# A change to a kernel

A Trainium2 kernel in raw Bass. Each change is traced through the code before it is run; then its result is given, and at the end why.

## The inputs

From the reference program:

~~~python
D_MODEL = 1024
BATCH = 1
SEQ = 512
DEPTH = 2
HEAD_DIM = 64
N_EVEN = (DEPTH + 1) // 2
N_ODD = DEPTH // 2
NORM_EPS = 1e-6
D_FF = ((8 * D_MODEL // 3 + 255) // 256) * 256
POOL_WINDOWS = (2, 4, 8, 16)
POOL_GROUPS = len(POOL_WINDOWS)
POOL_WIDTH = D_MODEL // 4
POOL_GC = POOL_WIDTH // POOL_GROUPS
ATTN_Q_HEADS = (3 * D_MODEL // 4) // HEAD_DIM
ATTN_KV_HEADS = ATTN_Q_HEADS // 3
GQA_GROUP = ATTN_Q_HEADS // ATTN_KV_HEADS
WINDOW = 128
ATTN_BLOCK = 128
ROPE_THETA = 10000.0
EVEN_IN = POOL_WIDTH + (ATTN_Q_HEADS + 2 * ATTN_KV_HEADS) * HEAD_DIM
EVEN_MIX = POOL_WIDTH + ATTN_Q_HEADS * HEAD_DIM
CONV_CH = D_MODEL // 2
CONV_K = 31
SSM_INNER = D_MODEL
SSM_HEAD_DIM = 64
SSM_HEADS = SSM_INNER // SSM_HEAD_DIM
SSM_GROUPS = 4
SSM_STATE = 128
SSM_CONV = 4
SSM_CHUNK = 128
SSM_XBC = SSM_INNER + 2 * SSM_GROUPS * SSM_STATE
ODD_IN = 2 * CONV_CH + SSM_INNER + SSM_XBC + 2 * SSM_HEADS
ODD_MIX = CONV_CH + SSM_INNER
GRID_W = 64
Q_BLOCK = 128
EPS = 1e-6
def setup_inputs(seed=0):
    out = dict(first_inputs(seed))
    for name, value in second_inputs(seed + 1).items():
        if name != "x":
            out[name + "_2"] = value
    return out
def setup_inputs(seed=0):
    import zlib
    import numpy as np
    out = dict(_drawn_inputs(seed))
    spreads = {}
    factors = {'ev_sink': 8.0,
     'cv_ln_b': 4.383,
     'ssm_conv_b': 2.782,
     'q_norm_g_2': 7.412,
     'k_norm_g_2': 7.501,
     'q_a_norm_g_2': 5.779}
    for name, (base, spread) in spreads.items():
        noise = np.random.default_rng([zlib.crc32(name.encode()), seed]).standard_normal(out[name].shape)
        drawn = base * np.exp(spread * noise) if base else spread * noise
        out[name] = jnp.asarray(drawn.astype(out[name].dtype))
    for name, factor in factors.items():
        out[name] = (out[name] * factor).astype(out[name].dtype)
    return out
~~~

## The kernel

This version passes the check below. Parts that the changes do not touch are left out, as marked.

~~~python
from contextlib import ExitStack
import concourse.bass as bass
import numpy as np
from concourse import mybir
P = 128
S = 512
D = 1024
KD = D // P
F = 2816
NF = F // P
EPS = 1e-6
RING = 6
AHEAD = 5
# ... lines 14 to 23 left out
ACCS = 5
# ... lines 25 to 29 left out
HD = 64
# ... lines 31 to 34 left out
for _i in range(5, 10):
    EVEN_ORDER += [("lin", _i)] + ([("grp", (_i - 7) // 2)] if _i in (7, 9) else []) + [("rot", _i - 1)]
EVEN_ORDER += [("val", 0), ("rot", 9), ("val", 1), ("turn", 0), ("turn", 1)]
CONV_K, CONV_T = 31, 4
SSM_K = 4
# ... lines 40 to 45 stand in the diff
ALU = mybir.AluOpType
ACT = mybir.ActivationFunctionType
# ... lines 48 to 51 left out
        self.blocks = 0
        self.tiles = 0
# ... lines 54 to 59 left out
        self.units = 0
# ... lines 61 to 67 left out
        k.blocks, k.tiles, k.hidden, k.sums, k.squares = self.blocks, self.tiles, self.hidden, self.sums, self.squares
        k.norms, k.xr, k.xn, k.units, k.heads = self.norms, self.xr, self.xn, self.units, self.heads
# ... lines 70 to 74 left out
class Chain:
    def __init__(self, eng, sem):
        self.eng, self.sem, self.n = eng, sem, 0
    def step(self, ins):
        self.n += 1
        ins.then_inc(self.sem, 1)
        return self.n
    def link(self, ins):
        self.eng.wait_ge(self.sem, self.step(ins))
def build(nc, t, stop=99):
    with ExitStack() as ctx:
        def sb(name, shape, dt=F32):
            return ctx.enter_context(nc.sbuf_tensor(name, shape, dt))
        def sem(name):
            return ctx.enter_context(nc.semaphore(name))
        def over(under, *tensors):
            with ExitStack() as same:
# ... lines 92 to 98 stand in the diff
        w_lo = sb("w_lo", [P, RING, 1024], F32R)
        w_hi = sb("w_hi", [P, RING, 1024], F32R)
# ... lines 101 to 105 left out
        sqsum = sb("sqsum", [P, S])
        tmp = sb("tmp", [P, 2, S])
        work = sb("work", [P, KD, S])
        sq = work[:, 6:8, :]
        factor = sqsum[:]
# ... lines 111 to 117 stand in the diff
            ("e_nsink", [P, 6, 2], F32), ("e_mask", [P, 2, P], BF16), ("e_ident", [P, P], BF16),
            ("e_pw", [P, 2, S], F32), ("e_u", [P, 2, S + 16], F32),
            ("e_a", [P, 2, S + 16], F32), ("e_qk", [P, 8, S], F32), ("e_v", [P, 2, S], F32),
            ("m_hi", [P, KD, S], F32R), ("m_lo", [P, KD, S], F32R))
        odd_fixed = [("o_tab", [P, 2 + 2 * P], F32), ("o_small", [P, 234], F32), ("o_a", [32, 2], F32),
                     ("o_r", [32, S], F32), ("o_dt", [P, 4, 32], F32), ("o_nr", [P, 4, 32], F32),
                     ("o_mask", [P, 2, P], BF16), ("identb", [P, P], BF16), ("o_r3", [96, S], BF16), ("o_part", [32, S], BF16),
                     ("o_pick", [96, 32], BF16), ("o_x", [P, KD, S], F32), ("o_b", [P, SG, S], F32),
                     ("o_c", [P, SG, S], F32)]
        o_tab, o_small, o_a, o_r, o_dt, o_nr, o_mask, identb, o_r3, o_part, o_pick, o_x, o_b, o_c, g_hi, g_lo, o_z, o_g, o_cv = over(
            "hh", *odd_fixed, ("g_hi", [P, CONV_T, S], F32R), ("g_lo", [P, CONV_T, S], F32R),
# ... lines 129 to 135 stand in the diff
        b_tab, b_small, c_hi, c_lo, b_qk, b_va, b_rot, _, b_qn, b_qr, b_kn, b_kr, b_vb = over(
            "hh", *tab2, *head2, *mid2, ("b_qn", [P, 4, S], F32), ("b_qr", [P, 2, S], F32), ("b_kn", [P, 4, S], F32),
            ("b_kr", [P, S], F32), ("b_vb", [P, 4, S], F32))
        (ya_hi, ya_lo, b_turned, yb_hi, yb_lo, mm_hi, mm_lo) = over(
            "hh", *[(n + "_", s, d) for n, s, d in tab2], ("ya_hi", [P, 4, S], F32R), ("ya_lo", [P, 4, S], F32R),
            ("b_turned", [P, 2, S], F32), ("yb_hi", [P, 4, S], F32R), ("yb_lo", [P, 4, S], F32R),
            ("mm_hi", [P, KD, S], F32R), ("mm_lo", [P, KD, S], F32R))[2:]
        c_raw = over("hh", *[(n + "__", s, d) for n, s, d in tab2 + head2 + mid2], ("c_raw", [P, QR + KR, S], F32))[-1]
        hh2, hl2, y_b = over("hh", ("hh2", [P, NH, S], F32R), ("hl2", [P, NH, S], F32R), ("y_b", [P, KD, S], F32))
        hh = sb("hh", [P, NF, S], F32R)
        hl = sb("hl", [P, NF, S], F32R)
        with ExitStack() as same:
            scores = [same.enter_context(nc.psum_tensor(f"scores{i}", [P, 2, S], F32)) for i in range(2)]
        bank = [ctx.enter_context(nc.psum_tensor(f"bank{i}", [P, S], F32)) for i in range(8)]
        gains_loaded, x_loaded = sem("gains_loaded"), [sem(f"x_loaded{i}") for i in range(PIECES)]
        pool_made, dve_made = sem("pool_made"), sem("dve_made")
        w_loaded = [sem(f"w_loaded{i}") for i in range(RING)]
        w_rounded, w_rest = sem("w_rounded"), sem("w_rest")
        blocks_done, acc_drained = sem("blocks_done"), sem("acc_drained")
        silu_done, hh_done, hl_done = sem("silu_done"), sem("hh_done"), sem("hl_done")
        y_squared, sum_used = sem("y_squared"), sem("sum_used")
        dve_step = sem("dve_step")
        x_ready, x_squared = sem("x_ready"), sem("x_squared")
        squares_added, c_added = sem("squares_added"), sem("c_added")
        squares_summed, std_ready = sem("squares_summed"), sem("std_ready")
        h_ready = sem("h_ready")
        rstd_ready, spread_ready = sem("rstd_ready"), sem("spread_ready")
        xn_ready, xh_ready, xl_ready = sem("xn_ready"), sem("xh_ready"), sem("xl_ready")
        half_done, x_added = sem("half_done"), sem("x_added")
        stored = sem("stored")
        side_done, raw_copied, rotated = sem("side_done"), sem("raw_copied"), sem("rotated")
        tables_loaded, odd_loaded = sem("tables_loaded"), sem("odd_loaded")
        pooled, pool_rounded, pool_split = sem("pooled"), sem("pool_rounded"), sem("pool_split")
        scores_ready, rowmax_ready, probs_ready = sem("scores_ready"), sem("rowmax_ready"), sem("probs_ready")
        sums_inverted, probs_scaled = sem("sums_inverted"), sem("probs_scaled")
        turned_a, turned_b, copied_a, copied_b = sem("turned_a"), sem("turned_b"), sem("copied_a"), sem("copied_b")
        attended, head_rounded, head_split = sem("attended"), sem("head_rounded"), sem("head_split")
        a_ready, glu_done, xbc_done, z_done = sem("a_ready"), sem("glu_done"), sem("xbc_done"), sem("z_done")
        xbc_convolved, conv_tap, conv_added, conv_product = (
# ... lines 175 to 181 stand in the diff
        gate_ready, merged, merged_rounded, merged_split = (sem(n) for n in ("gate_ready", "merged", "merged_rounded", "merged_split"))
# ... lines 183 to 187 left out
        def drained(n):
            return ACCS + n + 1
        widths = []
        rounded = [0]
        def half(h):
            return slice(h * HALF, (h + 1) * HALF)
        def load(sp, g, src):
            if g >= RING:
                sp.wait_ge(blocks_done, block_done(g - RING))
            sp.dma_start(w_raw[:, g % RING, 0:src.shape[1]], src).then_inc(w_loaded[g % RING], 16)
        def round_to(act, n):
            for g in range(rounded[0], min(n, len(widths))):
                act.wait_ge(w_loaded[g % RING], (g // RING + 1) * 16)
# ... lines 201 to 205 left out
        def rest_block(pool, g):
            slot, width = g % RING, widths[g]
            pool.wait_ge(w_rounded, g + 1)
            for at in range(0, width, PIECE):
                part = slice(at, min(at + PIECE, width))
                ins = pool.tensor_tensor(w_lo[:, slot, part], w_raw[:, slot, part], w_hi[:, slot, part].bitcast(F32), ALU.subtract)
            ins.then_inc(w_rest, 1)
# ... lines 213 to 221 left out
        def sum_squares(pe, src, first, mean=0, to=STAT):
# ... lines 223 to 226 left out
        def spread(pe, c, to=SPREAD):
# ... lines 228 to 231 left out
        def std(act, c, n, source=STAT):
            act.wait_ge(squares_summed, c.squares + n)
            act.activation(stat[:, 0, 0:4], bank[source][:, 0:4], ACT.Sqrt, bias=EPS).then_inc(std_ready, 1)
# ... lines 235 to 238 left out
        def post_sums_pe(pe, e, h):
            pe.wait_ge(sum_used, 2 + e.sums)
            pe.wait_ge(y_squared, e.at("ysq") - 1 + h)
            for n in (2 * h, 2 * h + 1):
                tok = slice(n * P, (n + 1) * P)
                pe.matmul(bank[STAT][:, n:n + 1], sqsum[:, tok], meancol[:, 0:1], start=n == 0, stop=False,
                          skip_group_check=True)
                mm = pe.matmul(bank[STAT][:, n:n + 1], sq[:, 1, tok], meancol[:, 0:1], start=False, stop=True,
                               skip_group_check=True)
# ... lines 248 to 287 left out
        def tail_square_act(act, c, e, h, y=None):
            if y is not None:
                act.wait_ge(acc_drained, drained(e.tiles - 2 + h))
                src = y[:, KD - 1, half(h)]
            else:
                act.wait_ge(*((half_done, e.at("half")) if h == 0 else (blocks_done, block_done(e.blocks - 1))))
# ... lines 294 to 333 left out
        def pre_dve(dve, ch, e, gain, prev):
# ... lines 335 to 349 left out
            for k in range(1, KD):
                ins = dve.tensor_tensor(sqsum[:], work[:, 0, :] if k == 1 else sqsum[:], work[:, k, :], ALU.add)
# ... lines 352 to 444 left out
        def add_squares(pool, c, n=KD):
            for k in range(1, n):
                pool.wait_ge(x_squared, c.at("sq") + k + 1)
                if k >= 2:
                    pool.wait_ge(squares_added, c.at("added") + k - 1)
                pool.tensor_tensor(sqsum[:], sq[:, 0, :] if k == 1 else sqsum[:], sq[:, k % 2, :], ALU.add)\
                    .then_inc(squares_added, 1)
# ... lines 452 to 557 left out
        def stream_sp(sp, g, arr, n, at=None, then=None):
# ... lines 559 to 562 left out
        def stream_pool(pool, g, n):
            for j in range(n):
                rest_block(pool, g + j)
# ... lines 566 to 653 left out
                        ch.link(dve.scalar_tensor_tensor(out=r[:, 2:4], in0=r[:, 0:2], scalar=-u["scale"], in1=u["nsink"],
                                                         op0=ALU.mult, op1=ALU.min))
# ... lines 656 to 660 left out
                        dve.tensor_scalar(r[:, 2:4], r[:, 0:2], -u["scale"], None, ALU.mult).then_inc(rowmax_ready, 1)
# ... lines 662 to 680 left out
        def attend_act(act, c, units, turned):
            n = len(units)
            for s in range(n + BEHIND + 2):
# ... lines 684 to 690 left out
                if s < n:
# ... lines 692 to 698 left out
                    for side in range(2):
                        scale = u["scale"] if u["col"] is None else stat[:, 0, u["col"] + side:u["col"] + side + 1]
                        ins = act.activation(pbuf[:, g % 4, side, 0:u["keys"]], scores[g % 2][:, side, 0:u["keys"]], ACT.Exp,
                                             bias=r[:, 2 + side:3 + side], scale=scale,
# ... lines 703 to 754 left out
        def even_pe(pe, c, e):
# ... lines 756 to 778 left out
            pe.wait_ge(acc_drained, drained(c.tiles + len(EVEN_ORDER) - 1))
# ... lines 780 to 800 left out
        def even_act(act, c):
            g = c.blocks
            for n, (kind, i) in enumerate(EVEN_ORDER):
# ... lines 804 to 807 left out
                if kind == "lin" and i >= 2:
                    act.wait_ge(blocks_done, block_done(g - 1))
                    act.activation(raw[:, i % 4, :], bank[(c.tiles + n) % ACCS][:], ACT.Copy).then_inc(raw_copied, 1)
                if kind == "grp":
                    act.wait_ge(acc_drained, drained(c.tiles + n))
                    act.activation(m_hi[:, i, :], tmp[:, i, :], ACT.Copy).then_inc(pool_rounded, 1)
# ... lines 814 to 817 left out
        def even_dve(dve, ch, c):
# ... lines 819 to 828 left out
            def pools(i):
                dve.wait_ge(acc_drained, drained(c.tiles + 1))
# ... lines 831 to 841 left out
            for n, (kind, i) in enumerate(EVEN_ORDER):
                src = bank[(c.tiles + n) % ACCS][:]
                if kind == "lin" and i < 2:
                    dve.wait_ge(blocks_done, block_done(c.blocks + i))
                    dve.tensor_tensor(e_u[:, i, 8:8 + S], src, factor, ALU.mult).then_inc(acc_drained, 1)
# ... lines 847 to 855 left out
                elif kind == "rot":
# ... lines 857 to 860 left out
                    dve.tensor_tensor(tmp[:, i % 2, :], src, e_tab[:, S:2 * S], ALU.mult).then_inc(acc_drained, 1)
                    dve.wait_ge(acc_drained, drained(c.tiles + n))
                    dve.tensor_tensor(e_qk[:, i - 2, :], e_qk[:, i - 2, :], tmp[:, i % 2, :], ALU.add)\
                       .then_inc(rotated, 1)
                elif kind == "grp":
                    side += 1
                    dve.wait_ge(side_done, side)
                    dve.wait_ge(rotated, sum(k == "rot" for k, _ in EVEN_ORDER[:n]))
                    dve.tensor_scalar(tmp[:, i, :], src, e_small[:, i:i + 1], None, ALU.mult).then_inc(acc_drained, 1)
# ... lines 870 to 877 left out
                else:
                    dve.wait_ge(blocks_done, block_done(c.blocks + 10 + i))
                    dve.tensor_tensor(e_vt[:, i, :], src, factor, ALU.mult).then_inc(acc_drained, 1)
                    if i == 0:
                        constants()
            dve.wait_ge(acc_drained, drained(c.tiles + len(EVEN_ORDER) - 1))
# ... lines 884 to 887 left out
            out_dve(dve, ch, k, 1, c.blocks + 12, y)
# ... lines 889 to 896 stand in the diff
                sp.dma_start(o_tab[:], t["tab_odd"]).then_inc(odd_loaded, 16)
                sp.dma_start(o_small[:], t["od_small"]).then_inc(odd_loaded, 16)
            stream_sp(sp, c.blocks, t["od_in"], ODD_LINS, RING - 1, tables)
            g = c.blocks + ODD_LINS
            for m in range(KD):
# ... lines 902 to 919 stand in the diff
            add_squares(pool, c, CONV_T)
# ... lines 921 to 941 stand in the diff
            c.add("side", 1 + 8)
# ... lines 943 to 946 left out
            c.add("added", CONV_T - 1)
# ... lines 948 to 954 stand in the diff
            for n in range(FIRST, LAST):
                project(pe, k, c.tiles + n, [xs_of(xh, xl, KD)])
            T = c.tiles + LAST
            pe.wait_ge(acc_drained, acc_free(T))
            pe.wait_ge(steps_ready, 1)
            for n in range(4):
                tok = slice(n * P, (n + 1) * P)
                pe.transpose(bank[T % ACCS][:, n * 32:(n + 1) * 32], work[0:32, 2, tok], ident[0:32, 0:32])
                mm = pe.transpose(bank[T % ACCS][:, P + n * 32:P + (n + 1) * 32], o_r[:, tok], ident[0:32, 0:32])
            mm.then_inc(side_done, 1)
            def turn(j):
                pe.wait_ge(acc_drained, acc_free(T + 1 + j))
                pe.wait_ge(xbc_done, 16)
                n, half = j // 2, j % 2
                for q in range(4):
                    mm = pe.transpose(bank[(T + 1 + j) % ACCS][:, q * P:(q + 1) * P],
                                      o_x[:, 4 * half + q, n * P:(n + 1) * P], ident[:])
                mm.then_inc(side_done, 1)
            for j in range(8):
                turn(j)
# ... lines 975 to 1001 stand in the diff
                    head, st = units[s]
                    if s >= 2:
                        pe.wait_ge(exps_ready, s - 1)
                    for d, (lo, hi, mask) in enumerate(((st * P, S, o_mask[:, 0, :]), (0, (st + 1) * P, o_mask[:, 1, :]))):
                        row = d * SH + head
                        out = bank[4 + 2 * (s % 2) + d]
                        pe.matmul(out[:, lo:hi], o_pick[:, row:row + 1].to_broadcast([96, P]), o_r3[:, lo:hi],
                                  start=True, stop=True)
# ... lines 1010 to 1028 stand in the diff
                pe.wait_ge(acc_drained, acc_free(T + m))
            pe.wait_ge(w_rest, B + 4)
            for k4 in range(CONV_T):
                pe.wait_ge(g_split, k4 + 1)
                if k4 == 2:
                    pe.wait_ge(squares_added, k.at("added") + KD - 1)
                    sum_squares(pe, sqsum, True)
                for m in range(2):
                    three(pe, bank[(T + m) % ACCS][:], (B + 2 * m) % RING, k4, g_hi[:, k4, :], g_lo[:, k4, :], k4 == 0, False)
            spread(pe, k)
            for k8 in range(KD):
                pe.wait_ge(xl_ready, c.xn + k8 + 1)
                for m in range(2):
                    b, at = divmod(CONV_T + k8, 8)
                    mm = three(pe, bank[(T + m) % ACCS][:], (B + 2 * m + b) % RING, at, xh[:, k8, :], xl[:, k8, :],
# ... lines 1044 to 1047 left out
            (gh, gl), (yh, yl) = xs_of(g_hi, g_lo, CONV_T), xs_of(xh, xl, 4)
            out_pe(pe, k, e, [(gh + yh, gl + yl), xs_of(xh, xl, 4, 4)], 2)
        def odd_act(act, c):
# ... lines 1051 to 1060 stand in the diff
                    act.activation(work[:, i % 2, :], work[:, i % 2, :], ACT.Sigmoid).then_inc(glu_done, 1)
# ... lines 1062 to 1069 stand in the diff
                elif n > 2 * CONV_T + 16:
                    i = n - 2 * CONV_T - 17
                    act.wait_ge(acc_drained, drained(T + n))
                    act.activation(o_z[:, i, :], o_z[:, i, :], ACT.Silu).then_inc(z_done, 1)
# ... lines 1074 to 1077 left out
            y_k.add("added", CONV_T - 1)
            y_k.add("std", 1)
# ... lines 1080 to 1111 stand in the diff
                    act.wait_ge(g_split, i - 1)
                act.activation(tmp[:, i % 2, :], o_cv[:, i, :], ACT.Silu, bias=o_small[:, LB + i:LB + i + 1],
                               scale=o_small[:, LG + i:LG + i + 1]).then_inc(g_silu, 1)
                act.wait_ge(g_silu, i + 1)
                act.activation(g_hi[:, i, :], tmp[:, i % 2, :], ACT.Copy).then_inc(g_rounded, 1)
            std(act, y_k, 1)
            for j in range(KD):
                act.wait_ge(xn_ready, c.at("xnr") + j + 1)
                act.activation(xh[:, j, :], tmp[:, j % 2, :], ACT.Copy).then_inc(xh_ready, 1)
            k.tiles = T + LAST + 9
            out_act(act, k, 2, B + LAST, o_y, 1)
        def odd_dve(dve, ch, c):
# ... lines 1124 to 1132 left out
            taps = [(i, j) for j in TAPS for i in (0, 1)] + [(2, j) for j in TAPS]
            last = {}
            def tap():
                if not taps:
                    return
# ... lines 1138 to 1144 stand in the diff
                dve.wait_ge(blocks_done, block_done(B + n))
                if n < 2 * CONV_T:
                    i = n // 2
                    dst = work[:, i % 2, :] if n % 2 else o_g[:, i, :]
# ... lines 1149 to 1155 stand in the diff
                if n < 2 * CONV_T + 16:
# ... lines 1157 to 1174 stand in the diff
                            at = ch.step(ins)
# ... lines 1176 to 1182 stand in the diff
                    dve.scalar_tensor_tensor(out=Bq, in0=A, scalar=-1.0, in1=A, op0=ALU.mult, op1=ALU.min)\
                       .then_inc(dt_arg, 1)
# ... lines 1185 to 1191 stand in the diff
                    ch.link(dve.tensor_scalar(C, Bq, 2.0, None, ALU.add))
                    ch.link(dve.reciprocal(C, C))
# ... lines 1194 to 1200 left out
                elif n == 2 * CONV_T + 20:
# ... lines 1202 to 1207 left out
                    dve.scalar_tensor_tensor(out=o_r[:], in0=C, scalar=o_tab[0:32, SIGN:SIGN + 1], in1=Bq,
                                             op0=ALU.mult, op1=ALU.add).then_inc(steps_ready, 1)
                elif n == 2 * CONV_T + 21:
                    dve.wait_ge(steps_ready, 1)
                    ch.link(dve.tensor_copy(o_r3[0:32, :], o_r[:]))
                    ch.link(dve.tensor_tensor(Bq, o_r[:], o_r3[0:32, :], ALU.subtract))
# ... lines 1214 to 1276 stand in the diff
                    dve.tensor_tensor(o_x[:, j, :], o_x[:, j, :], o_z[:, j, :], ALU.mult).then_inc(gated, 1)
            for i in range(CONV_T):
                dve.wait_ge(g_rounded, i + 1)
                dve.tensor_tensor(g_lo[:, i, :], tmp[:, i % 2, :], g_hi[:, i, :].bitcast(F32), ALU.subtract)\
# ... lines 1281 to 1490 left out
        def mix2_act(act, c, layer):
# ... lines 1492 to 1494 left out
            for kind, i in ORDER2:
# ... lines 1496 to 1504 left out
                if kind in ("qk", "cq", "kv"):
# ... lines 1506 to 1509 left out
                    dst = b_qk[:, i, :] if kind == "qk" else c_raw[:, i if kind == "cq" else QR + i, :]
# ... lines 1511 to 1523 left out
            for m in range(KD):
                for q in range(2):
# ... lines 1526 to 1528 left out
                    act.activation(work[:, q, :], work[:, q, :], ACT.Sigmoid,
                                   bias=b_small[:, 8 + KD * q + m:9 + KD * q + m]).then_inc(gate_ready, 1)
# ... lines 1531 to 1536 left out
        def mix2_dve(dve, ch, c):
# ... lines 1538 to 1542 left out
            for kind, i in ORDER2:
                if kind == "add":
                    first, many = (0, QR) if i == CQ else (QR, KR)
                    dve.wait_ge(x_squared, c.at("sq") + first + many)
                    for q in range(first + 1, first + many):
                        ins = dve.tensor_tensor(b_sq(first), b_sq(first), b_sq(q), ALU.add)
# ... lines 1549 to 1601 left out
                elif kind in ("rot", "rotkr", "rotup"):
                    side, rots = side + 1, rots + 1
                    dst, _ = rotated_tile(kind, i)
# ... lines 1605 to 1731 left out
        for kind, _ in PHASES:
# ... lines 1733 to 1745 left out
        def _(sp):
# ... lines 1747 to 1767 left out
        def _(pool):
# ... lines 1769 to 1787 left out
        def _(pe):
# ... lines 1789 to 1809 left out
        def _(act):
# ... lines 1811 to 1838 left out
        def _(dve):
# ... lines 1840 to 1890 left out
def second_table():
    f = np.float32
    row, col = np.repeat(np.arange(S // 64), 64).astype(f), np.tile(np.arange(64), S // 64).astype(f)
    def angles(dim):
        half = dim // 2
# ... lines 1896 to 1901 left out
def lay_out(a):
# ... lines 1903 to 1919 left out
    for g in range(4):
        half = slice(g % 2 * HD, g % 2 * HD + HD)
# ... lines 1922 to 1946 left out
    ins, ups, kvs, gates, outs, smalls, fup, fdown = ([] for _ in range(8))
# ... lines 1948 to 1982 left out
~~~

## The check

Each version is built for the chip and then run in the instruction-level simulator with its race detector on. The run must end, and the outputs must be finite and agree with the reference within bounds. A version can fail by a data race, a semaphore race, a deadlock, NaN or inf, wrong values, a read of memory that it has not written, or a refusal by the build. The simulator fills memory that was never written with NaN and refuses most reads of bytes that still belong to an earlier tile. The race detector takes semaphore waits and drains, with what follows from them, as order. Queue order serves between TensorE's matmuls and transposes, except in the row-tile case below; on another engine it does not order a compute instruction's write after an earlier compute instruction's read, whatever the distance. It also counts as data races, when nothing orders them, two engines on one PSUM bank and 32-partition quadrant, reads included; two matmuls from different row tiles of one tiling mode into one bank and quadrant; and two Pool instructions in which different Q7 cores both read or both write the same 16 partitions, the cores being counted from each operand's start partition. A wait on an engine's compute instruction covers its earlier compute instructions. Most reads of SBUF or PSUM bytes last written under another tensor's name are refused, padding included.

## Change 1, to the kernel above

~~~diff
--- before.py
+++ after.py
@@ -40,6 +40,7 @@
 SH, SG, SN = 16, 4, 128
 ODD_LINS = 2 * CONV_T + 16 + 1 + 8
 LOG_TERMS = 7
+WEIGHTS, SCAN = 6, 3
 QR, KR = 3, 2
 RAWS = 5
 QK = 96
@@ -92,7 +93,7 @@
                 return [same.enter_context(nc.sbuf_tensor(name, shape, dt)) for name, shape, dt in tensors]
         x = sb("x", [P, KD, S])
         y, = over("xh", ("y", [P, KD, S], F32))
-        o_xf, o_xb = over("xh, xl", ("o_xf", [P, 4, D], F32), ("o_xb", [P, 4, D], F32))
+        o_xt, o_e = over("xh, xl", ("o_xt", [P, 4, D], F32), ("o_e", [P, WEIGHTS, 640], F32))
         xh = sb("xh", [P, KD, S], F32R)
         xl = sb("xl", [P, KD, S], F32R)
         w_raw, = over("w_lo", ("w_raw", [P, RING, 1024], F32))
@@ -111,7 +112,6 @@
         sig, h = work[:, 0:2, :], work[:, 2:4, :]
         pbuf = work[:].rearrange("p (g a) s -> p g a s", a=2)
         raw = work[:, 2:6, :]
-        o_e = work[:, 0:4, :].rearrange("p a b -> p (a b)")[:, 0:1920].rearrange("p (a b) -> p a b", a=3)
         BF16 = mybir.dt.bfloat16
         e_tab, e_wg, e_small, e_nsink, e_mask, e_ident, e_pw, e_u, e_a, e_qk, e_v, m_hi, m_lo = over(
             "hh", ("e_tab", [P, 2560], F32), ("e_wg", [P, 2, P], F32), ("e_small", [P, 14], F32),
@@ -129,7 +129,7 @@
             ("o_z", [P, KD, S], F32), ("o_g", [P, CONV_T, S], F32), ("o_cv", [P, CONV_T, S], F32))
         o_cb, o_y = over("hh", *[(n + "_", s, d) for n, s, d in odd_fixed], ("o_cb", [P, 2, 4, S], F32),
                          ("o_y", [P, KD, S], F32))[-2:]
-        o_sum, o_product = work[:, 4, :], work[:, 4:6, :]
+        o_sum, o_product = sqsum[:], tmp[:]
         tab2 = [("b_tab", [P, 4 * S + 2 * P], F32), ("b_small", [P, 24], F32)]
         head2 = [("c_hi", [P, QR + KR, S], F32R), ("c_lo", [P, QR + KR, S], F32R)]
         mid2 = [("b_qk", [P, RAWS, S], F32), ("b_va", [P, S], F32), ("b_rot", [P, P], F32), ("gap2", [P, 2 * S - P], F32)]
@@ -175,7 +175,9 @@
             sem(n) for n in ("xbc_convolved", "conv_tap", "conv_added", "conv_product"))
         dt_arg, dt_exp, steps_ready = sem("dt_arg"), sem("dt_exp"), sem("steps_ready")
         centered, normed, g_silu, g_rounded, g_split = (sem(n) for n in ("centered", "normed", "g_silu", "g_rounded", "g_split"))
-        scaled_in, cb_summed, cb_copied = sem("scaled_in"), sem("cb_summed"), sem("cb_copied")
+        cb_summed, cb_copied = sem("cb_summed"), sem("cb_copied")
+        xbc_drained, xbc_begun, g_made = sem("xbc_drained"), sem("xbc_begun"), sem("g_made")
+        conv_made, conv_copied = sem("conv_made"), sem("conv_copied")
         decays_spread, exps_ready, weighted = sem("decays_spread"), sem("exps_ready"), sem("weighted")
         scanned, pair_read, gated = sem("scanned"), sem("pair_read"), sem("gated")
         up_done, rstd2_ready, cn_ready = sem("up_done"), sem("rstd2_ready"), sem("cn_ready")
@@ -889,8 +891,9 @@
         SIGN, BACK, MASK_F, MASK_B = 0, 1, 2, 2 + P
         CW, CB_, LG, LB, SW, SB, DS, NG, DTB, ALOG = 0, 124, 128, 132, 136, 200, 216, 224, 232, 233
         LAST = 2 * CONV_T + 25
-        PRODUCTS_AT = 0
-        LN_AT = 46
+        MEAN_AT, VAR_AT = 14, 26
+        CONV_AT = 2 * CONV_T + 1
+        DWC = 5
         def odd_sp(sp, c):
             def tables():
                 sp.wait_ge(blocks_done, block_done(c.blocks - 1))
@@ -902,18 +905,25 @@
                 for b, nk in enumerate((8, 4)):
                     load(sp, g + 2 * m + b, t["od_out"][m][:, b * 1024:b * 1024 + nk * P])
         def odd_pool(pool, c):
-            stream_pool(pool, c.blocks, ODD_LINS)
             g = c.blocks + ODD_LINS
-            pool.wait_ge(steps_ready, 1)
+            loaded = CONV_AT + AHEAD + 1
+            stream_pool(pool, c.blocks, loaded)
+            pool.wait_ge(g_made, 1)
             ch = Chain(pool, conv_tap)
-            ch.link(conv(pool, 3, TAPS[0]))
+            ch.link(conv(pool, 3, TAPS[0], o_cv[:, 3, :]))
             for q, j in enumerate(TAPS[1:]):
                 d = j - CONV_K // 2
                 a, b = max(0, -d), min(S, S - d)
                 pool.wait_ge(conv_product, q + 1)
                 ch.link(pool.tensor_tensor(o_cv[:, 3, a:b], o_cv[:, 3, a:b], o_product[:, q % 2, a + d:b + d], ALU.add))
-            pool.wait_ge(weighted, PRODUCTS_AT + CONV_K)
+                if loaded < ODD_LINS:
+                    rest_block(pool, c.blocks + loaded)
+                    loaded += 1
+            stream_pool(pool, c.blocks + loaded, ODD_LINS - loaded)
+            stream_pool(pool, g, RING)
+            pool.wait_ge(acc_drained, drained(c.tiles + LAST - 1))
             for i in range(1, CONV_T):
+                pool.wait_ge(conv_copied, min(i + 1, CONV_T - 1))
                 if i > 1:
                     pool.wait_ge(conv_added, i - 1)
                 pool.tensor_tensor(o_sum, o_cv[:, 0, :] if i == 1 else o_sum, o_cv[:, i, :], ALU.add).then_inc(conv_added, 1)
@@ -921,21 +931,19 @@
             k = c.copy()
             k.add("sq", CONV_T)
             k.add("added", CONV_T - 1)
-            for n in range(2 * KD):
-                if n == RING:
-                    add_squares(pool, k)
-                rest_block(pool, g + n)
+            add_squares(pool, k)
+            stream_pool(pool, g + RING, 2 * KD - RING)
         TAPS = [CONV_K // 2] + [j for j in range(CONV_K) if j != CONV_K // 2]
         def tap_weight(i, j):
             return o_small[:, CW + i * CONV_K + j:CW + i * CONV_K + j + 1]
-        def conv(eng, i, j):
+        def conv(eng, i, j, out):
             d = j - CONV_K // 2
             w = tap_weight(i, j)
             if d == 0:
-                return eng.tensor_scalar(o_cv[:, i, :], o_g[:, i, :], w, o_small[:, CB_ + i:CB_ + i + 1], ALU.mult, ALU.add)
+                return eng.tensor_scalar(out, o_g[:, i, :], w, o_small[:, CB_ + i:CB_ + i + 1], ALU.mult, ALU.add)
             a, b = max(0, -d), min(S, S - d)
-            return eng.scalar_tensor_tensor(out=o_cv[:, i, a:b], in0=o_g[:, i, a + d:b + d], scalar=w,
-                                            in1=o_cv[:, i, a:b], op0=ALU.mult, op1=ALU.add)
+            return eng.scalar_tensor_tensor(out=out[:, a:b], in0=o_g[:, i, a + d:b + d], scalar=w,
+                                            in1=out[:, a:b], op0=ALU.mult, op1=ALU.add)
         def odd_end(c):
             c.blocks += ODD_LINS + 2 * KD
             c.tiles += LAST + 1 + 8
@@ -948,7 +956,9 @@
             norm_end(c)
             out_end(c)
         def ssm_units():
-            return [(head, st) for head in range(SH) for st in range(4)]
+            return [(2 * pair + side, st) for pair in range(SH // 2) for st in range(4) for side in range(2)]
+        def next_group(s):
+            return 0 if s == 0 else s // 16 + 1 if s % 16 == 4 and s // 16 + 1 < SG else None
         def odd_pe(pe, c, e):
             k = c.copy()
             k.blocks += FIRST
@@ -975,27 +985,32 @@
             pe.wait_ge(acc_drained, drained(T + 8))
             units = ssm_units()
             n = len(units)
-            for s in range(n + 2):
-                if s == 0 or (s % 16 == 12 and s < 60):
-                    grp = 0 if s == 0 else s // 16 + 1
-                    if grp < SG:
-                        for st in range(4):
-                            q = grp * 4 + st
-                            if q >= 2:
-                                pe.wait_ge(cb_copied, q - 1)
-                            pe.matmul(bank[q % 2][:], o_b[:, grp, st * P:(st + 1) * P], o_c[:, grp, :],
-                                      start=True, stop=True).then_inc(cb_summed, 1)
-                if s == LN_AT:
+            pe.wait_ge(conv_copied, CONV_T - 1)
+            for s in range(n + SCAN + 1):
+                grp = next_group(s)
+                if grp is not None:
+                    if s > VAR_AT:
+                        pe.wait_ge(normed, CONV_T)
+                    elif s > MEAN_AT:
+                        pe.wait_ge(centered, CONV_T)
+                    for st in range(4):
+                        q = grp * 4 + st
+                        if q >= 2:
+                            pe.wait_ge(cb_copied, q - 1)
+                        pe.matmul(bank[q % 2][:], o_b[:, grp, st * P:(st + 1) * P], o_c[:, grp, :],
+                                  start=True, stop=True).then_inc(cb_summed, 1)
+                if s == MEAN_AT:
                     pe.wait_ge(conv_added, CONV_T - 1)
-                    pe.wait_ge(cb_copied, 16)
+                    pe.wait_ge(cb_copied, 8)
                     sum_squares(pe, o_sum, True, 1, 0)
-                elif s == LN_AT + 2:
+                elif s == MEAN_AT + 2:
                     spread(pe, k, 1)
                     k.norms += 1
-                elif s == LN_AT + 10:
+                elif s == VAR_AT:
                     pe.wait_ge(squares_added, c.at("added") + CONV_T - 1)
+                    pe.wait_ge(cb_copied, 12)
                     sum_squares(pe, sqsum, True, 1, 0)
-                elif s == LN_AT + 13:
+                elif s == VAR_AT + 3:
                     spread(pe, k, 1)
                     k.norms += 1
                 if s < n:
@@ -1010,19 +1025,20 @@
                         mm = pe.matmul(out[:, st * P:(st + 1) * P], identb[:], mask, start=False, stop=True,
                                        skip_group_check=True)
                     mm.then_inc(decays_spread, 1)
-                if 0 <= s - 2 < n:
-                    head, st = units[s - 2]
-                    half, pair = slice(head % 2 * HD, (head % 2 + 1) * HD), head // 2
-                    pe.wait_ge(weighted, s - 1)
-                    if head % 2 == 0 and st == 0 and pair >= 2:
+                if s > SCAN and s % 2 == 0:
+                    pair, st = units[s - SCAN][0] // 2, units[s - SCAN][1]
+                    pe.wait_ge(weighted, s - SCAN + 1)
+                    if st == 0 and pair >= 2:
                         pe.wait_ge(pair_read, pair - 1)
-                    out, cols = bank[2 + pair % 2], slice(head * HD, (head + 1) * HD)
-                    wide = S - st * P
-                    ex = o_e[:, (s - 2) % 3, :]
-                    pe.matmul(out[half, st * P:S], o_xf[:, st, cols], ex[:, 0:wide], start=st == 0, stop=False,
-                              skip_group_check=True)
-                    pe.matmul(out[half, 0:(st + 1) * P], o_xb[:, st, cols], ex[:, wide:640], start=False, stop=st == 3,
-                              skip_group_check=True).then_inc(scanned, 1)
+                    out, wide = bank[2 + pair % 2], S - st * P
+                    for side in range(2):
+                        ex, cols = o_e[:, (s - SCAN - 1 + side) % WEIGHTS, :], slice((2 * pair + side) * HD, (2 * pair + side + 1) * HD)
+                        pe.matmul(out[side * HD:(side + 1) * HD, st * P:S], o_xt[:, st, cols], ex[:, 0:wide], start=st == 0,
+                                  stop=False, skip_group_check=True)
+                    for side in range(2):
+                        ex, cols = o_e[:, (s - SCAN - 1 + side) % WEIGHTS, :], slice((2 * pair + side) * HD, (2 * pair + side + 1) * HD)
+                        pe.matmul(out[side * HD:(side + 1) * HD, 0:(st + 1) * P], o_xt[:, st, cols], ex[:, wide:640], start=False,
+                                  stop=st == 3, skip_group_check=True).then_inc(scanned, 1)
             k.add("added", CONV_T - 1)
             B, T = c.blocks + ODD_LINS, T + 9
             for m in range(2):
@@ -1051,10 +1067,19 @@
             act.wait_ge(odd_loaded, 32)
             act.activation(o_a[:, 0:1], o_small[0:32, ALOG:ALOG + 1], ACT.Exp).then_inc(a_ready, 1)
             B, T = c.blocks, c.tiles
+            def product(q):
+                if q >= 2:
+                    act.wait_ge(conv_tap, q)
+                act.activation(o_product[:, q % 2, :], o_g[:, 3, :], ACT.Copy, scale=tap_weight(3, TAPS[q + 1]))\
+                   .then_inc(conv_product, 1)
             for n in range(LAST):
                 if n:
                     round_ahead(act, B + n)
                 tile = bank[(T + n) % ACCS][:]
+                if n >= CONV_AT:
+                    if n == CONV_AT:
+                        act.wait_ge(g_made, 1)
+                    product(n - CONV_AT)
                 if n < 2 * CONV_T and n % 2 == 1:
                     i = n // 2
                     act.wait_ge(acc_drained, drained(T + n))
@@ -1062,8 +1087,11 @@
                 elif 2 * CONV_T <= n < 2 * CONV_T + 16:
                     i = n - 2 * CONV_T
                     dst = (o_x[:, i, :] if i < 8 else o_b[:, i - 8, :] if i < 12 else o_c[:, i - 12, :])
+                    act.wait_ge(xbc_drained, i + 1)
+                    act.activation(tile, work[:, 2 + i % 2, :], ACT.Identity, bias=o_small[:, SB + i:SB + i + 1],
+                                   scale=o_small[:, SW + i * SSM_K + 2:SW + i * SSM_K + 3]).then_inc(xbc_begun, 1)
                     act.wait_ge(xbc_convolved, i + 1)
-                    act.activation(dst, tmp[:, i % 2, :], ACT.Silu).then_inc(xbc_done, 1)
+                    act.activation(dst, tile, ACT.Silu).then_inc(xbc_done, 1)
                 elif n == 2 * CONV_T + 16:
                     act.wait_ge(dt_arg, 1)
                     act.activation(work[0:32, 3, :], work[0:32, 3, :], ACT.Exp).then_inc(dt_exp, 1)
@@ -1080,32 +1108,32 @@
             def square_y(j):
                 act.wait_ge(gated, j + 1)
                 square(act, y_k, j, o_x)
+            for q in range(LAST - CONV_AT, CONV_K - 1):
+                product(q)
             round_ahead(act, B + LAST)
+            for i in range(CONV_T - 1):
+                act.wait_ge(conv_made, i + 1)
+                act.activation(o_cv[:, i, :], bank[DWC + i][:], ACT.Copy).then_inc(conv_copied, 1)
             for s, (head, st) in enumerate(ssm_units()):
                 act.wait_ge(decays_spread, s + 1)
-                if s >= 3:
-                    act.wait_ge(scanned, s - 2)
+                if s >= WEIGHTS:
+                    act.wait_ge(scanned, s - WEIGHTS + 1)
                 wide = S - st * P
-                act.activation(o_e[:, s % 3, 0:wide], bank[4 + 2 * (s % 2)][:, st * P:S], ACT.Exp,
-                               bias=o_nr[:, st, head:head + 1])
-                act.activation(o_e[:, s % 3, wide:640], bank[5 + 2 * (s % 2)][:, 0:(st + 1) * P], ACT.Exp,
+                e = o_e[:, s % WEIGHTS, :]
+                act.activation(e[:, 0:wide], bank[4 + 2 * (s % 2)][:, st * P:S], ACT.Exp, bias=o_nr[:, st, head:head + 1])
+                act.activation(e[:, wide:640], bank[5 + 2 * (s % 2)][:, 0:(st + 1) * P], ACT.Exp,
                                bias=o_nr[:, st, SH + head:SH + head + 1]).then_inc(exps_ready, 1)
-                q = s - PRODUCTS_AT
-                if 0 <= q < CONV_K - 1:
-                    act.wait_ge(conv_tap, 1 + max(0, q - 1))
-                    act.activation(o_product[:, q % 2, :], o_g[:, 3, :], ACT.Copy, scale=tap_weight(3, TAPS[q + 1]))\
-                       .then_inc(conv_product, 1)
-                if s == LN_AT + 6:
+                if s == MEAN_AT + 6:
                     for i in range(CONV_T):
                         act.wait_ge(centered, i + 1)
                         square(act, c, i, o_cv)
-                elif s == LN_AT + 11:
+                elif s == VAR_AT + 1:
                     std(act, c, 2, 0)
-                elif s > LN_AT + 11:
-                    square_y(s - LN_AT - 12)
+                elif s > VAR_AT + 1 and s % 8 == 0:
+                    square_y(s // 8 - 4)
             for i in range(CONV_T):
                 if i == 2:
-                    for j in range(len(ssm_units()) - LN_AT - 12, KD):
+                    for j in range(len(ssm_units()) // 8 - 4, KD):
                         square_y(j)
                 act.wait_ge(normed, i + 1)
                 if i >= 2:
@@ -1138,7 +1166,11 @@
                 i, j = taps.pop(0)
                 if i in last:
                     dve.wait_ge(dve_step, last[i])
-                last[i] = ch.step(conv(dve, i, j))
+                ins = conv(dve, i, j, bank[DWC + i][:])
+                if j == TAPS[-1]:
+                    ins.then_inc(conv_made, 1)
+                else:
+                    last[i] = ch.step(ins)
             A, Bq, C, Dq = (work[0:32, q, :] for q in (2, 3, 4, 5))
             for n in range(LAST):
                 src = bank[(T + n) % ACCS]
@@ -1149,7 +1181,11 @@
                     dve.tensor_tensor(dst, src[:], factor, ALU.mult).then_inc(acc_drained, 1)
                     if n % 2:
                         dve.wait_ge(glu_done, i + 1)
-                        ch.link(dve.tensor_tensor(o_g[:, i, :], o_g[:, i, :], work[:, i % 2, :], ALU.mult))
+                        ins = dve.tensor_tensor(o_g[:, i, :], o_g[:, i, :], work[:, i % 2, :], ALU.mult)
+                        if i < CONV_T - 1:
+                            ch.link(ins)
+                        else:
+                            ins.then_inc(g_made, 1)
                     for _ in range(3 if n >= 4 else 0):
                         tap()
                     continue
@@ -1157,18 +1193,19 @@
                     i = n - 2 * CONV_T
                     if i >= 2:
                         dve.wait_ge(xbc_done, i - 1)
-                    o = tmp[:, i % 2, :]
+                        dve.sem_inc(acc_drained, 1)
+                    o = bank[(T + n) % ACCS]
                     def w(j):
                         return o_small[:, SW + i * SSM_K + j:SW + i * SSM_K + j + 1]
                     src = work[:, 2 + i % 2, :]
-                    dve.tensor_tensor(src, bank[(T + n) % ACCS][:], factor, ALU.mult).then_inc(acc_drained, 1)
+                    dve.tensor_tensor(src, o[:], factor, ALU.mult).then_inc(xbc_drained, 1)
                     tap()
-                    dve.wait_ge(acc_drained, drained(T + n))
-                    at = ch.step(dve.tensor_scalar(o, src, w(2), o_small[:, SB + i:SB + i + 1], ALU.mult, ALU.add))
+                    dve.wait_ge(xbc_drained, i + 1)
+                    dve.wait_ge(xbc_begun, i + 1)
                     for j, (a, b, d) in ((0, (2, S, -2)), (1, (1, S, -1)), (3, (0, S - 1, 1))):
-                        if j == 1:
+                        if j:
                             tap()
-                        dve.wait_ge(dve_step, at)
+                            dve.wait_ge(dve_step, at)
                         ins = dve.scalar_tensor_tensor(out=o[:, a:b], in0=src[:, a + d:b + d], scalar=w(j), in1=o[:, a:b],
                                                        op0=ALU.mult, op1=ALU.add)
                         if j < 3:
@@ -1176,7 +1213,8 @@
                         else:
                             ins.then_inc(xbc_convolved, 1)
                 elif n == 2 * CONV_T + 16:
-                    dve.wait_ge(xbc_convolved, 16)
+                    dve.wait_ge(xbc_done, 16)
+                    dve.sem_inc(acc_drained, 2)
                     dve.tensor_tensor(A, src[0:32, :], factor[0:32, :], ALU.mult).then_inc(acc_drained, 1)
                     dve.wait_ge(acc_drained, drained(T + n))
                     ch.link(dve.tensor_scalar(A, A, o_small[0:32, DTB:DTB + 1], None, ALU.add))
@@ -1185,7 +1223,7 @@
                 else:
                     i = n - 2 * CONV_T - 17
                     dve.tensor_tensor(o_z[:, i, :], src[:], factor, ALU.mult).then_inc(acc_drained, 1)
-                    for _ in range((6, 0, 0, 1, 1, 6, 6, 6)[i]):
+                    for _ in range((6, 2, 2, 2, 3, 6, 6, 6)[i]):
                         tap()
                 if n == 2 * CONV_T + 18:
                     dve.wait_ge(dt_exp, 1)
@@ -1214,63 +1252,56 @@
                     ch.link(dve.tensor_copy(o_part[:], Bq))
                     ch.link(dve.tensor_copy(o_r3[32:64, :], o_part[:]))
                     ch.link(dve.tensor_tensor(o_r3[64:96, :], Bq, o_part[:], ALU.subtract))
-            dve.wait_ge(dve_step, ch.n)
+            while taps:
+                tap()
             k = c.copy()
             T2, side = T + LAST, c.at("side")
             dve.wait_ge(side_done, side + 1)
             ch.link(dve.tensor_copy(o_dt[:], bank[T2 % ACCS][:, 0:P]))
             dve.tensor_scalar(o_nr[:], bank[T2 % ACCS][:, P:2 * P], -1.0, None, ALU.mult).then_inc(acc_drained, 1)
             dve.wait_ge(acc_drained, drained(T2))
-            def scale_in(j):
+            for j in range(8):
                 n, half = j // 2, j % 2
-                src = bank[(T2 + 1 + j) % ACCS][:].rearrange("p (h d) -> p h d", d=HD)
                 dve.wait_ge(side_done, side + 2 + j)
-                for d, dst in enumerate((o_xf, o_xb)):
-                    step = o_dt[:, n, d * SH + 8 * half:d * SH + 8 * half + 8].unsqueeze(2).broadcast_to([P, 8, HD])
-                    ins = dve.tensor_tensor(dst[:, n, half * S:(half + 1) * S].rearrange("p (h d) -> p h d", d=HD),
-                                            src, step, ALU.mult)
-                    ins.then_inc(scaled_in if d == 0 else acc_drained, 1)
-            for j in range(8):
-                scale_in(j)
+                dve.tensor_copy(o_xt[:, n, half * S:(half + 1) * S], bank[(T2 + 1 + j) % ACCS][:]).then_inc(acc_drained, 1)
             dve.wait_ge(z_done, KD)
             units = ssm_units()
             n = len(units)
-            for s in range(n + 3):
-                tap()
-                if s == LN_AT + 1:
+            for s in range(n + SCAN + 1):
+                if s == MEAN_AT + 1:
                     dve.wait_ge(squares_summed, c.squares + 1)
                     dve.tensor_copy(stat[:, 1, 0:4], bank[0][:, 0:4]).then_inc(rstd_ready, 1)
-                elif s in (LN_AT + 4, LN_AT + 5):
+                elif s in (MEAN_AT + 4, MEAN_AT + 5):
                     dve.wait_ge(spread_ready, c.norms + 1)
-                    for i in (0, 1) if s == LN_AT + 4 else (2, 3):
+                    for i in (0, 1) if s == MEAN_AT + 4 else (2, 3):
                         dve.tensor_tensor(o_cv[:, i, :], o_cv[:, i, :], bank[1][:], ALU.subtract).then_inc(centered, 1)
-                elif s == LN_AT + 12:
+                elif s == VAR_AT + 2:
                     dve.wait_ge(std_ready, c.at("std") + 1)
                     dve.reciprocal(stat[:, 1, 0:4], stat[:, 0, 0:4]).then_inc(rstd_ready, 1)
-                elif s in (LN_AT + 14, LN_AT + 15):
+                elif s in (VAR_AT + 4, VAR_AT + 5):
                     dve.wait_ge(spread_ready, c.norms + 2)
                     dve.wait_ge(centered, CONV_T)
-                    for i in (0, 1) if s == LN_AT + 14 else (2, 3):
+                    for i in (0, 1) if s == VAR_AT + 4 else (2, 3):
                         dve.tensor_tensor(o_cv[:, i, :], o_cv[:, i, :], bank[1][:], ALU.mult).then_inc(normed, 1)
-                if s == 0 or (s % 16 == 12 and s < 60):
-                    grp = 0 if s == 0 else s // 16 + 1
-                    if grp < SG:
-                        for st in range(4):
-                            dve.wait_ge(cb_summed, grp * 4 + st + 1)
-                            dve.tensor_copy(o_cb[:, grp % 2, st, :], bank[st % 2][:]).then_inc(cb_copied, 1)
+                grp = next_group(s)
+                if grp is not None:
+                    for st in range(4):
+                        dve.wait_ge(cb_summed, grp * 4 + st + 1)
+                        dve.tensor_copy(o_cb[:, grp % 2, st, :], bank[st % 2][:]).then_inc(cb_copied, 1)
                 if s < n:
                     head, st = units[s]
                     grp, wide = head // 4, S - st * P
-                    if head % 4 == 0 and st == 0:
+                    if s % 16 == 0:
                         dve.wait_ge(cb_copied, 4 * grp + 4)
                     dve.wait_ge(exps_ready, s + 1)
-                    e, cb = o_e[:, s % 3, :], o_cb[:, grp % 2, st, :]
-                    dve.tensor_tensor(e[:, 0:wide], e[:, 0:wide], cb[:, st * P:S], ALU.mult)
-                    dve.tensor_tensor(e[:, wide:640], e[:, wide:640], cb[:, 0:(st + 1) * P], ALU.mult)\
-                       .then_inc(weighted, 1)
-                if s - 3 >= 0 and (s - 3) % 8 == 7:
-                    j = (s - 3) // 8
-                    dve.wait_ge(scanned, s - 2)
+                    e, cb = o_e[:, s % WEIGHTS, :], o_cb[:, grp % 2, st, :]
+                    for d, (at, cols) in enumerate(((slice(0, wide), slice(st * P, S)), (slice(wide, 640), slice(0, (st + 1) * P)))):
+                        ins = dve.scalar_tensor_tensor(out=e[:, at], in0=e[:, at], scalar=o_dt[:, st, d * SH + head:d * SH + head + 1],
+                                                       in1=cb[:, cols], op0=ALU.mult, op1=ALU.mult)
+                    ins.then_inc(weighted, 1)
+                if s > SCAN and (s - SCAN - 1) % 8 == 7:
+                    j = (s - SCAN - 1) // 8
+                    dve.wait_ge(scanned, s - SCAN)
                     dve.scalar_tensor_tensor(out=o_x[:, j, :], in0=o_x[:, j, :], scalar=o_small[:, DS + j:DS + j + 1],
                                              in1=bank[2 + j % 2][:], op0=ALU.mult, op1=ALU.add).then_inc(pair_read, 1)
                     dve.wait_ge(pair_read, j + 1)
~~~

### Trace

1. Hunks in order.
- Constants WEIGHTS=6, SCAN=3.
- `o_xt`, `o_e` laid over xh, xl; the old `o_e` in `work` goes.
- `o_sum`, `o_product` become sqsum, tmp.
- Semaphores: `scaled_in` out; `xbc_drained`, `xbc_begun`, `g_made`, `conv_made`, `conv_copied` in.
- Pool: channel 3 convolution starts at g_made, interleaved with rest blocks.
- `conv` takes an output; DVE taps go to banks 5-7.
- Units reordered to pair/st/side; `next_group`.
- PE: group and statistics positions, paired scan matmuls.
- Act: products from n=9, xbc base tap written into PSUM, copies of banks 5-7.
- DVE: taps, `sem_inc`, plain copy to `o_xt`, step folded into the weights.

2. Space. o_xt is 4*1024*4 = 16384 bytes, exactly xh. o_e is 6*640*4 = 15360, inside xl's 16384. DVE writes o_xt after `side_done, side + 2 + j`, and act writes o_e after `decays_spread`; both PE instructions follow every projection, so the xh and xl reads are over. Eight copies cover all of o_xt. Each e row is written 0:wide and wide:640, wide=512-128st, the second part 128(st+1) wide: full. The later xh write follows xn_ready, which comes after the DVE loop's final `scanned` wait.

3. acc_drained count. n=0..7 give 8. xbc tiles: i=2..15 give 14 through `sem_inc`, n=24 gives 2, then dt 1 and z 8: 33 = LAST. Is the early release safe? At i, `xbc_done, i-1` means act's Silu of tile i-2 has read its bank, and DVE's taps precede that through xbc_convolved. The sequencer increment follows that wait. Could an engine increment on acc_drained still be pending? The last one is n=7, finished before glu_done 4 was seen. No ambiguity. PE tile n needs tile n-5, released at DVE n-3; no cycle.

4. xbc tile. DVE reads the bank and writes `work[:, 2+i%2]`, xbc_drained. Act waits i+1, writes the bank, xbc_begun. DVE waits it, runs j=0, then taps and waits `at` for j=1 and j=3, then xbc_convolved; act reads. The two engines alternate on the bank. Operands: in0 SBUF, in1 PSUM, fp32 output, so one PSUM tensor input, as the Trainium skill's PSUM page requires. Act's base is w(2)*src+bias, the same value as before. Slot reuse at i+2 is behind xbc_done.

5. Tap count. 3*31=93. n=4..7: 12. xbc: one plus two (j=1,3), 16*3=48. z: 6+2+2+2+3+6+6+6=33. Total 93, so the `while` is empty. First tap (0,15) covers the whole bank before partial ones; o_g[:,0] and o_g[:,1] are linked. Each later tap waits last[i]. conv_made: (0,30), (1,30), (2,30) in that order, matching `conv_made, i + 1`.

6. Do banks 5-7 meet another user? Projection tiles use banks 0-4. Values of STAT and SPREAD are in left-out lines; the normalisation's bank use ends before factor exists, and DVE uses factor from n=0, before the first tap at n=4. Decays write banks 4-7 only after `pe.wait_ge(conv_copied, CONV_T - 1)`. Bank 4 is freed by `acc_drained, drained(T + 8)`.

7. Pool and act products. product(q) at n=9+q waits conv_tap q, given by pool iteration q-2. That iteration has passed rest blocks up to 12+q, needing w_rounded 13+q. `round_ahead` is left out; with AHEAD=5 even 14+q are rounded at n=9+q. Middle: q=15, n=24 needs 28, has at least 29. Last in the loop: q=23, n=32; then 24..29 follow. Pool interleaves blocks 15..32 in 18 trips. Then `stream_pool(pool, g, RING)` needs blocks up to 38, which act's `round_ahead(act, B + LAST)` must cover. The old pool also needed those six before `add_squares(pool, k)`, whose result PE waits for before it finishes the first output blocks, so the old run could only end if they were rounded there.

8. sqsum as o_sum. Pool waits `drained(c.tiles + LAST - 1)`, so all factor reads ended. conv_copied 2, 3, 3 covers o_cv 0..2; o_cv[3] is Pool's own, linked. PE reads at s=14. Centred squares overwrite sqsum only after x_squared, behind centered and the mean spread. The y squares overwrite it after act's `std(act, c, 2, 0)`, which waits for PE's read at s=26.

9. Scan loop. Units: pair=s//8, st=(s%8)//2. PE s=4: units 0,1, weighted 2. s=34: units 30,31, weighted 32. s=66: units 62,63, weighted 64. Act at s reuses slot s%6 after scanned s-5, meaning unit s-6 done; PE gives that at s-2 or s-3, before act's decays are due. DVE s=11 waits scanned 8, s=67 waits 64, both reachable. Sides write partitions 0-63 and 64-127, so each `start` clears its own quadrants. Bank reuse waits `pair_read, pair - 1`.

10. Groups load at s=0,4,20,36. Is DVE's write of o_cb slot 0 at s=20 ordered after its own reads for units 14,15? Act's slot wait behind exps_ready gives scanned 14, which alone is insufficient. But DVE s=19 waited scanned 16, and PE had waited weighted 16. Closed; s=36 is the same with scanned 32.

11. Banks 0,1. Mean: cb_copied 8 at s=14; DVE copies at 15, spread 16, centered 18-19, PE waits centered 4 before group 2 at s=20. Variance: cb_copied 12 at 26, act std at 27, DVE 28, spread 29, normed 30-31, PE waits normed 4 at s=36. Each engine reaches its step without needing later ones: DVE 28 needs exps_ready 28, issued before act's std.

12. g_hi lies over o_cb slot 0. Act writes g_hi after its loop, having waited scanned 58, so group 2's reads (units to 47) are over; group 3 lives in slot 1, under g_lo, which DVE writes after scanned 64. square_y: s=32,40,48,56 give 0..3, then 4..7; gated 4 comes at DVE s=35.

13. Arithmetic. Exp times o_dt times C·B, then unscaled x: equal to the old product, since o_dt belongs to the source token on the partition, index d*16+head < 32.

14. Weighing. No fault followed from any printed line. The riskiest access is the early bank release through `sem_inc`, closed by `dve.wait_ge(xbc_done, i - 1)`; next is o_cb reuse at s=20, closed by the scanned 16 wait. Left-out bank constants and `round_ahead` leave some doubt. The forecast is a pass.

Verdict before the run: it passes the check (chance of passing: 80 in 100).

### Result

The version passed the check. It also gave the right result on a Trainium2 chip.

## Why change 1 passed

A near version read memory that it had not written, or went out of bounds:

~~~text
RuntimeError: Attempt to read data for sbuf tensor o_xt (id: 8) accessed memory that's potentially conflicting with
  - o_e (line 93, 
~~~

From that version to this one:

~~~diff
--- before.py
+++ after.py
@@ -94,6 +94,5 @@
         x = sb("x", [P, KD, S])
         y, = over("xh", ("y", [P, KD, S], F32))
-        o_xt, = over("xh", ("o_xt", [P, 4, D], F32))
-        o_e, = over("xl", ("o_e", [P, WEIGHTS, 640], F32))
+        o_xt, o_e = over("xh, xl", ("o_xt", [P, 4, D], F32), ("o_e", [P, WEIGHTS, 640], F32))
         xh = sb("xh", [P, KD, S], F32R)
         xl = sb("xl", [P, KD, S], F32R)
@@ -1131,9 +1130,9 @@
                 elif s == VAR_AT + 1:
                     std(act, c, 2, 0)
-                elif s > MEAN_AT + 6 and s % 8 == 0:
-                    square_y(s // 8 - 3)
+                elif s > VAR_AT + 1 and s % 8 == 0:
+                    square_y(s // 8 - 4)
             for i in range(CONV_T):
                 if i == 2:
-                    for j in range(len(ssm_units()) // 8 - 3, KD):
+                    for j in range(len(ssm_units()) // 8 - 4, KD):
                         square_y(j)
                 act.wait_ge(normed, i + 1)
~~~

The easiest place to break is where `o_xt` and `o_e` lie. The helper does `with ExitStack() as same:` and then returns the tensors, so leaving the block frees their space. Its string such as `"xh, xl"` appears in no allocation shown. Within one call the tensors stack up; the next call, with nothing kept between, starts again at the same address.

The near version made two calls, one labelled `"xh"` and one `"xl"`. With nothing kept between them, both tensors start at the base of `xh`: `o_xt` spans 16384 bytes per partition and `o_e` 15360, so the weights lie on the transposed input. The message names this pair: a read of `o_xt` met bytes belonging to `o_e`. The label `"xl"` moved nothing.

The passing line, `o_xt, o_e = over("xh, xl", ...)`, holds both in one stack. `o_e` then follows at offset 16384, the start of `xl`, and ends at 31744, inside the 32768 bytes of the two. Both stay live through the scan: DVE fills `o_xt` before it, act writes `o_e` for each unit, and PE reads both for each pair. The other lines that differ move the `square_y` calls later; those calls square `o_x` and touch neither of the two tensors in the message.

The deciding rule is in the code, the scope of `same`; the message confirms it. The overlap is of real bytes, so wrong scan results on a chip are likely (not run). This version gave the right result there.

The trace in hindsight. The forecast was right. Step 2 came nearest: sizes 16384 and 15360 are correct, and `o_e` does lie in `xl`, but it took that placement as given and never read the `same` scope that makes one call differ from two. Step 14 therefore ranked `sem_inc` and `o_cb` reuse as riskiest and missed the layout. Steps 3 and 10 do close those two from printed lines. Steps 6 and 7 leaned on left-out lines, the values of STAT and SPREAD and the body of `round_ahead`; the pass settles them for the simulator's check, and the chip result was right too.

To carry over. When a change lays two live tensors over old space through a helper that frees its allocations on return, check that both come from the same call or that their bytes do not overlap: with nothing kept between them, separate calls restart at the same address, whatever the label says.
